# A change to a kernel

A Trainium2 kernel in raw Bass. Each change is traced through the code before it is run; then its result is given, and at the end why.

## The inputs

From the reference program:

~~~python
D_MODEL = 1024
BATCH = 1
SEQ = 512
DEPTH = 2
CTX_LEN = 256
GRID_W = 64
N_BRANCH = 4
BRANCH_W = D_MODEL // N_BRANCH
MLA_HEADS = 4
MLA_NOPE = 64
MLA_ROPE = 32
MLA_V = 64
MLA_Q_LORA = 256
MLA_KV_LORA = 128
ML_HEADS = 4
ML_DH = 64
ML_CONV = 3
ML_CHUNK = 64
GLA_HEADS = 4
GLA_DK = 32
GLA_DV = 64
GLA_RANK = 16
GLA_TAU = 16.0
GLA_CHUNK = 64
DIFF_HEADS = 4
DIFF_DQK = 32
DIFF_DV = 64
ROPE_DIM = 32
ROPE_BASE = 10000.0
Q_BLOCK = 128
N_EXPERTS = 16
EC_CAPACITY = 2
EXPERT_FF = 1408
NEG_BIG = -1e30
EPS = 1e-6
MLA_COLS = (MLA_Q_LORA, MLA_KV_LORA, MLA_ROPE)
ML_COLS = (2 * ML_HEADS * ML_DH, ML_HEADS * ML_DH, ML_HEADS * ML_DH, 2 * ML_HEADS, 2 * ML_HEADS)
GLA_COLS = (GLA_HEADS * GLA_DK, GLA_HEADS * GLA_DK, GLA_HEADS * GLA_DV, GLA_HEADS * GLA_DV, 2 * GLA_RANK)
DIFF_COLS = (DIFF_HEADS * 2 * DIFF_DQK, DIFF_HEADS * 2 * DIFF_DQK, DIFF_HEADS * DIFF_DV)
MIXER_COLS = (sum(MLA_COLS), sum(ML_COLS), sum(GLA_COLS), sum(DIFF_COLS))
N_IN = sum(MIXER_COLS)
~~~

The reference program's inputs, by name, type and shape:

~~~text
x: float32 [1, 512, 1024]
c: float32 [1, 1024]
ctx: float32 [1, 256, 1024]
c_ctx: float32 [1024]
w_ada: float32 [2, 1024, 6144]
b_ada: float32 [2, 6144]
g_mix_pre: float32 [2, 1024]
g_mix_post: float32 [2, 1024]
g_ffn_pre: float32 [2, 1024]
g_ffn_post: float32 [2, 1024]
w_in: float32 [2, 1024, 3024]
g_q_lat: float32 [2, 256]
w_uq: float32 [2, 256, 384]
g_kv_lat: float32 [2, 128]
w_ukv: float32 [2, 128, 512]
w_conv: float32 [2, 3, 512]
b_conv: float32 [2, 512]
b_igate: float32 [2, 2, 4]
b_fgate: float32 [2, 2, 4]
g_mlstm_out: float32 [2, 256]
w_alpha2: float32 [2, 2, 16, 128]
b_alpha: float32 [2, 2, 128]
g_gla_out: float32 [2, 256]
diff_lambda: float32 [2, 4, 32]
g_diff_out: float32 [2, 256]
w_branch: float32 [2, 4, 256, 1024]
w_gate: float32 [2, 1024, 4096]
b_gate: float32 [2, 4096]
w_out: float32 [2, 1024, 1024]
w_router: float32 [2, 1024, 16]
w_e_gate: float32 [2, 16, 1024, 1408]
w_e_up: float32 [2, 16, 1024, 1408]
w_e_down: float32 [2, 16, 1408, 1024]
~~~

## The kernel

This version passes the check below. Parts that the changes do not touch are left out, as marked.

~~~python
import math
from contextlib import ExitStack
import numpy as np
import concourse.bass as bass
from concourse import mybir
F32 = mybir.dt.float32
ALU = mybir.AluOpType
AF = mybir.ActivationFunctionType
AX = mybir.AxisListType
P = 128
D = 1024
KD = D // P
CTX, LAT = 256, 512
T = CTX + LAT
# ... lines 15 to 20 left out
CAP_L, CAP_C = 2 * LAT // NE, 2 * CTX // NE
# ... lines 22 to 24 left out
SLOTS = 3
SLOT = KD * 512
# ... lines 27 to 36 left out
for _L in range(DEPTH):
    for _i, _name in enumerate(layer_pieces(_L)):
# ... lines 39 to 91 left out
        self.eng, self.sems, self.own = eng, sems, own
# ... lines 93 to 102 left out
    def nth(self, name, by=1):
        return self.value(name, by)
# ... lines 105 to 110 left out
def hybrid_layers(nc, I, out, stop=None):
    ctx = ExitStack()
    with ctx:
        def sb(name, cols):
            return ctx.enter_context(nc.sbuf_tensor(name, [P, cols], F32))
# ... lines 116 to 118 left out
        ring = sb("ring", SLOTS * SLOT)
# ... lines 120 to 135 left out
        psum = ctx.enter_context(nc.psum_tensor("psum", [P, 4096], F32))
        banks = [psum[:, i * 512:(i + 1) * 512] for i in range(8)]
# ... lines 138 to 144 left out
        names = ["dve_order", "act_order", "pool_order", "a_done", "a_free", "d_done", "d_free", "x_free", "row_free", "pv_done",
                 "g_done", "g_free", "s_done", "s_free", "t_done", "t_free", "wbr0", "wbr1", "x_saved", "x_back", "ml_stored", "ml_bc0", "ml_bc1", "ml_bc2", "ml_bc3",
# ... lines 147 to 153 left out
        sems = {n: ctx.enter_context(nc.semaphore(n)) for n in names}
        def source(L, name):
            if name[:3] == "ada":
                l, p = divmod(int(name[3:]), PIECES_ADA)
                return 512, I["w_ada"][l, :, 512 * p:512 * (p + 1)]
            if name[:2] == "mg":
                c0 = int(name[2]) * D + int(name[3]) * 512
                return 512, I["w_gate"][L, :, c0:c0 + 512]
            if name[:2] == "wo":
                c0 = int(name[2]) * 512
                return 512, I["w_out"][L, :, c0:c0 + 512]
            i = ("mla0", "ml0", "ml1", "gl0", "gl1", "df0", "df1").index(name)
            c0 = sum(W_IN_SPLIT[:i])
            return W_IN_SPLIT[i], I["w_in"][L, :, c0:c0 + W_IN_SPLIT[i]]
        EXP_W = (512, 512, 512, 512, 384, 384)
        EXP_DOWN = (4, 4, 3)
        def slot(n, w=512, k=KD):
            s = (n % SLOTS) * SLOT
            return ring[:, s:s + k * w].rearrange("p (k n) -> p k n", k=k)
        def run(n, cols):
            s = (n % SLOTS) * SLOT
            return ring[:, s:s + cols]
        w_in = [sems[f"w_in{i}"] for i in range(SLOTS)]
        def landings(n):
            return 16 * (n // SLOTS + 1)
        marks = {}
        rings = {"a": [(0, tuple(range(8)))], "d": [(0, (3, 4, 5))], "g": [(0, (6, 7))], "t": [(0, (6, 7))]}
        def ring_bank(kind, n):
            start, of = [r for r in rings[kind] if r[0] <= n][-1]
            return banks[of[(n - start) % len(of)]]
        def score_bank(maps, i):
            if maps == 2:
# ... lines 186 to 191 stand in the diff
            return list(range(CT if L == DEPTH - 1 else 0, NT))
        def chunks(L):
            return range(CTX if L == DEPTH - 1 else 0, T, 256)
        def unit(L, u):
            n_, r = divmod(u, KD * len(chunks(L)))
            dt, x = divmod(r, len(chunks(L)))
            return n_, dt, chunks(L)[x]
        def branch_units(L):
            return KD * len(chunks(L))
        def ml_quota(L):
            m = (branch_units(L) - ML_GAP - ML_END) // 4
            assert 4 * m + ML_GAP + ML_END == branch_units(L)
            head = [sum(j == k * NT // m for k in range(m)) for j in range(NT)]
            return head * 4
        MG_ROWS = 6
        def xn_first(L):
            return 1 + sum(len(qtiles(l)) + NT for l in range(L))
        ML_GAP, ML_EARLY, ML_END, GL_END, DF_GAP, DF_END = 5, 2, 3, 2, 2, 2
        def gl_quota(L):
            q = [(6, 2, (1, 0, 1, 0, 1, 1)), (4, 2, (1, 0, 1, 0, 1, 1))] if len(chunks(L)) == 3 else \
                [(5, 1, (1, 0, 1, 0)), (3, 1, (1, 0, 1, 0))]
            assert sum(a + b + sum(x) for a, b, x in q) + GL_END == branch_units(L)
            return q
        def item_units(L, i):
            n = branch_units(L)
            return 1 if DF_GAP <= i < n - DF_END else 0
        def area(start, cols):
            assert start + cols <= WORK_W, (start, cols)
            return work[:, start:start + cols]
        def views(spec):
            at, d = 0, {}
            for n, w in spec:
                d[n] = area(at, w)
                at += w
# ... lines 226 to 233 left out
        o = 8 * T
        a_qtm = area(o, NT * 384).rearrange("p (t h c) -> p t h c", t=NT, h=4)
        a_ktm = area(o + NT * 384, NT * 384).rearrange("p (t h c) -> p t h c", t=NT, h=4)
        a_v = area(o + 2 * NT * 384, NT * 256).rearrange("p (t h c) -> p t h c", t=NT, h=4)
        a_kr = area(o + 2 * NT * 384 + NT * 256, NT * 32).rearrange("p (t c) -> p t c", t=NT)
        a_tmp = area(o + 2 * NT * 384 + NT * 256 + NT * 32, 4 * 16 * 16)
        a_P = area(o, 2 * T).rearrange("p (b t) -> p b t", b=2)
        a_PT = area(o + 2 * T, T)
        a_y = area(o + 3 * T, NT * 256).rearrange("p (t c) -> p t c", t=NT)
        a_sc = area(o + 3 * T + NT * 256, NT * 256)
        RAW = 4 * 772
        m_raw = area(0, RAW).rearrange("p (i t) -> p i t", i=4)
        m_W = area(0, 4 * T).rearrange("p (b d t) -> p b d t", b=2, d=2)
        m_qk = area(RAW, 4 * T).rearrange("p (i t) -> p i t", i=4)
        m_v = area(RAW + 4 * T, NT * 4 * 65).rearrange("p (t h c) -> p t h c", t=NT, h=4)
        o = RAW + 4 * T + NT * 260
        m_F = area(o, 2 * T).rearrange("p (d t) -> p d t", d=2)
        m_g = area(o + 2 * T, 2 * T).rearrange("p (d t) -> p d t", d=2)
        m_M = area(o + 4 * T, 2 * T).rearrange("p (d t) -> p d t", d=2)
        o += 6 * T
        m_tmp = area(o, T)
        m_gE = area(o + T, 192)
        m_y = area(o + T + 192, NT * 256).rearrange("p (t c) -> p t c", t=NT)
        m_sc = area(o + T + 192 + NT * 256, NT * 256)
        m_den = small[:, 640:652].rearrange("p (i t) -> p i t", i=2)
        m_bc = [m_sc, area(RAW + 4 * T + NT * 260, 2 * T), area(RAW + 6 * T + NT * 260, 2 * T), area(RAW + 8 * T + NT * 260, 2 * T)]
        m_bc = [x.rearrange("p (d t) -> p d t", d=2) for x in m_bc]
        gI, gF = area(13504, T), area(13504 + T, T)
        g_q, g_k = area(0, T), area(T, T)
        g_lg = area(2 * T, 2 * T).rearrange("p (d t) -> p d t", d=2)
        g_t1, g_t2 = area(4 * T, T), area(5 * T, T)
# ... lines 265 to 271 stand in the diff
        g_y = area(19 * T, NT * 256).rearrange("p (t c) -> p t c", t=NT)
        g_A = (area(21 * T, 512), g_t1[:, 0:512])
        g_sl = area(21 * T + 512, 256)
        g_sc = area(15 * T, NT * 256)
        d_q = area(17 * T, 2 * T).rearrange("p (i t) -> p i t", i=2)
        d_k = area(2 * T, 2 * T).rearrange("p (i t) -> p i t", i=2)
        d_v = area(4 * T, NT * 256).rearrange("p (t h c) -> p t h c", t=NT, h=4)
        d_y = area(6 * T, NT * 256).rearrange("p (t c) -> p t c", t=NT)
        d_sc = area(8 * T, NT * 256)
        d_tm = area(8 * T, NT * 512).rearrange("p (t c) -> p t c", t=NT)
        d_tmp = area(12 * T, 4 * 256)
        d_P = area(12 * T, 4 * T).rearrange("p (b m t) -> p b m t", b=2, m=2)
        d_PT = area(16 * T, T)
        o_y = area(0, NT * D).rearrange("p (t d) -> p t d", t=NT)
        o_junk = area(14 * D, 512)
        o_row = area(14 * D + 512, 2048).rearrange("p (j n) -> p j n", j=2)
        o_diag = area(6 * D, 2048).rearrange("p (j k c) -> p j k c", j=2, k=KD)
        o_x = area(8 * D, NT * D).rearrange("p (t d) -> p t d", t=NT)
        e_xn = area(0, NT * D).rearrange("p (t d) -> p t d", t=NT)
        e_junk = area(6 * D, 1024)
        e_aff = area(6 * D, 96).rearrange("p (t e) -> p t e", t=NT)
        e_pos = area(6 * D + 96, 96).rearrange("p (t e) -> p t e", t=NT)
        e_ys = area(7 * D, 1024)
        e_xs = area(14 * D, KD * CAPS).rearrange("p (k j) -> p k j", k=KD)
        e_hidT = area(14 * D + KD * CAPS, NF * CAPS).rearrange("p (f j) -> p f j", f=NF)
        xr = X.rearrange("p t d -> p (t d)")
        e_affT, e_wk, e_mk, e_cu = (xr[:, i * T:(i + 1) * T] for i in range(4))
        e_sel = xr[:, 0:NT * CAPS].rearrange("p (t j) -> p t j", t=NT)
        e_ta = xr[:, NT * CAPS:NT * (CAPS + 2)].rearrange("p (t c) -> p t c", t=NT)
        e_rows = xr[:, NT * (CAPS + 2):NT * (CAPS + 2) + D]
        e_hid = xr[:, 4 * T:4 * T + FF]
# ... lines 303 to 340 left out
        def _(pe):
            c = Order(pe, sems, None)
            st = {"a": 0, "d": 0, "g": 0, "s": 0, "t": 0, "unit": 0}
            def job(kind):
                n = st[kind]
                start, of = rings[kind][-1]
                if n - start >= len(of):
                    pe.wait_ge(sems[kind + "_free"], n - len(of) + 1)
                st[kind] = n + 1
                return ring_bank(kind, n)
            def ring(kind, of):
                pe.wait_ge(sems[kind + "_free"], st[kind])
                rings[kind].append((st[kind], of))
            def all_free(kind):
                pe.wait_ge(sems[kind + "_free"], st[kind])
# ... lines 356 to 358 left out
            def stir(kind, n):
                start, of = rings[kind][-1]
                if st[kind] - start >= len(of):
                    pe.wait_ge(sems[kind + "_free"], st[kind] - len(of) + 1)
                stir_bank(ring_bank(kind, st[kind]), n)
            def used(n, kind="a"):
                piece_done[n] = (kind + "_done", st[kind])
            def fm(w, c0, M, off, n):
                b = job("a")
# ... lines 368 to 370 left out
            def tm(w, c0, n, t):
                b = job("a")
# ... lines 373 to 375 left out
            def transpose_tiles(kind, src, tiles, rows=P):
                b = job(kind)
                for i, t in enumerate(tiles):
# ... lines 379 to 382 left out
            def norm_transposes(L, xn):
# ... lines 384 to 387 left out
                ring("a", (0, 1, 2))
            def turn_tile(t, xn):
                pe.wait_ge(sems["xn"], c.nth("xn"))
                for kk, kind in enumerate("at"):
                    b = job(kind)
# ... lines 393 to 395 left out
                marks["turned", t] = (st["a"], st["t"])
            def weights(n):
                pe.wait_ge(w_in[n % SLOTS], landings(n))
            def ada_rows(q):
                n = PIECE[0, f"ada{q}"]
                weights(n)
                b = job("a")
                w = slot(n)
                for k in range(KD):
                    at = 32 * (k % 2)
                    ins = pe.matmul(b[at:at + 32, :], s_sc[:, k, :], w[:, k, :], start=(k < 2), stop=(k >= KD - 2))
                ins.then_inc(sems["a_done"], 1)
                used(n)
            def ada_turn(q):
                pe.wait_ge(sems["mrow"], c.nth("mrow"))
                b = job("a")
# ... lines 412 to 415 left out
            def merge_units(L, count):
                for _ in range(count):
                    n_, dt, off = unit(L, st["unit"])
                    st["unit"] += 1
# ... lines 420 to 428 left out
                    b = job("g")
# ... lines 430 to 442 left out
            def mla(L):
# ... lines 444 to 451 left out
                def squares_of(rows, tiles):
                    b = job("a")
# ... lines 454 to 466 left out
                def queries(t):
                    b = job("d")
                    for i in range(2):
                        ins = pe.matmul(b[:, 0:384], a_ql[:, i, t * P:(t + 1) * P], uq[:, i, :], start=(i == 0), stop=(i == 1))
                    ins.then_inc(sems["d_done"], 1)
# ... lines 472 to 474 left out
                b = job("d")
                for t in range(NT):
                    ins = pe.transpose(b[:, t * 32:(t + 1) * 32], a_krf[0:32, t * P:(t + 1) * P], ident[0:32, 0:32])
                ins.then_inc(sems["d_done"], 1)
                for t in first[1:] + [t for t in QT if t < CT]:
                    queries(t)
                for t in range(NT):
                    b = job("a")
# ... lines 483 to 491 left out
                ring("d", (3, 4))
                ring("a", (2, 5))
# ... lines 494 to 498 left out
            def attention(L, items, maps, q, k, p, PT, v):
                def scores(i, it):
                    n = sum(n for _, n in key_pieces(it[1]))
                    if st["s"] >= groups:
                        pe.wait_ge(sems["s_free"], st["s"] - groups + 1)
                    st["s"] += 1
                    b = score_bank(maps, i)
                    for at in range(0, n, 512):
                        ln = min(n - at, 512)
                        for m in range(maps):
                            ins = pe.matmul(b[:, m, at:at + ln], q(it, m), k(it, m, at, ln), start=True, stop=True)
                    ins.then_inc(sems["s_done"], 1)
                def turn(i, it):
# ... lines 512 to 517 left out
                    marks[("T", L, maps, it)] = st["d"]
                def weigh(it):
                    pe.wait_ge(sems["d_free"], st["d"])
                    b = job("d")
# ... lines 522 to 525 left out
                    ins.then_inc(sems["d_done"], 1)
                pe.wait_ge(sems["s_free"], st["s"])
                groups = 3 - maps
                scores(0, items[0])
                if maps == 1:
                    scores(1, items[1])
                for i, it in enumerate(items):
                    if maps == 2:
                        if i + 1 < len(items):
                            scores(i + 1, items[i + 1])
# ... lines 536 to 540 left out
                    if i + 2 < len(items):
                        scores(i + 2, items[i + 2])
# ... lines 543 to 549 left out
                pe.wait_ge(sems["s_free"], st["s"])
                all_free("a")
                all_free("d")
                ring("a", (0, 1, 2))
                ring("d", (3, 4, 5))
            def mlstm(L):
# ... lines 556 to 568 left out
                ring("g", (0, 1, 2))
                merge_units(L, ML_GAP)
                pe.wait_ge(sems["ml_rows"], c.nth("ml_rows"))
                b = job("d")
                for part, src in enumerate((m_g, m_F)):
                    for d in range(2):
                        for t in range(NT):
                            at = part * 96 + (d * NT + t) * 8
                            ins = pe.transpose(b[:, at:at + 8], src[0:8, d, t * P:(t + 1) * P], ident[0:8, 0:8])
                ins.then_inc(sems["d_done"], 1)
                pe.wait_ge(sems["ml_qk"], c.nth("ml_qk"))
                quota = ml_quota(L)
                def products(h, j):
                    hp = (h % 2) * 64
                    for off, n in (QS if j < CT else QS[:1]):
                        b = job("d")
                        pe.matmul(b[:, 0:n], m_qk[hp:hp + 64, 2 + h // 2, j * P:(j + 1) * P],
                                       m_qk[hp:hp + 64, h // 2, off:off + n], start=True, stop=True).then_inc(sems["d_done"], 1)
# ... lines 587 to 600 left out
                            for t in ts:
                                ins = pe.matmul(banks[6 + d][:, t * 65:t * 65 + 65], m_W[:, j % 2, d, t * P:(t + 1) * P],
                                                m_v[:, j, h, :], start=(j == 0 and t == ts[0]),
                                                stop=(j == ml_last(d, t)), skip_group_check=True)
                        ins.then_inc(sems["pv_done"], 1)
                merge_units(L, ML_END)
                finish_transposes(m_y)
                pe.wait_ge(sems["x_free"], c.nth("x_free"))
                ring("g", (6, 7))
            def gla(L):
                n0 = PIECE[L, "gl0"]
                weights(n0)
                w = slot(n0, W_IN_SPLIT[3])
                for off, n in SEG:
                    fm(w, 0, 48, off, n)
                for off, n in QS:
                    fm(w, 48, P, off, n)
                for off, n in SEG:
                    fm(w, 48 + P, P, off, n)
                used(n0)
                weights(n0 + 1)
                w = slot(n0 + 1)
                for t in range(NT):
                    tm(w, 0, 512 if t in QT else 256, t)
                used(n0 + 1)
                all_free("a")
                quota = gl_quota(L)
                wa = pk("w_alpha").rearrange("p (d n) -> p d n", d=2)
                for d in range(2):
                    for off, n in SEG:
# ... lines 631 to 640 stand in the diff
                    pe.wait_ge(sems["d_free"], st["d"])
                    for i in range(11):
                        ch = gla_chunk(d, i)
                        t, r = ch // 2, (ch % 2) * 64
                        b = job("d")
                        pe.matmul(b[:, 0:256], g_ke[r:r + 64, t * P:(t + 1) * P], g_v[r:r + 64, t, :],
                                       start=True, stop=True).then_inc(sems["d_done"], 1)
                        if i == 5:
                            merge_units(L, at_states // 2)
# ... lines 650 to 663 stand in the diff
                        for r in range(2):
                            pe.matmul(b[r * 64:r * 64 + 64, 0:256], g_qd[:, t * P + r * 64:t * P + r * 64 + 64],
                                      g_S[:, 2 * t + r, :], start=True, stop=False, skip_group_check=True)
                        for h in range(4):
                            ins = pe.matmul(b[:, h * 64:h * 64 + 64], g_A[i % 2][:, h * P:(h + 1) * P],
                                            g_v[:, t, h * 64:h * 64 + 64], start=False, stop=True, skip_group_check=True)
# ... lines 670 to 677 stand in the diff
                w = slot(n0)
                for t in range(NT):
                    tm(w, 0, 512, t)
                used(n0)
                weights(n0 + 1)
                w = slot(n0 + 1, 256)
                for t in range(NT):
                    tm(w, 0, 256, t)
                used(n0 + 1)
                merge_units(L, DF_GAP)
                stir("a", 7)
                pe.wait_ge(sems["mla_rope"], c.nth("mla_rope"))
                for i in range(2):
                    for off, n in QS:
                        transpose_tiles("a", lambda t: d_tm[:, t, i * P:(i + 1) * P], seg_tiles(off, n))
                    for off, n in SEG:
                        transpose_tiles("a", lambda t: d_tm[:, t, 256 + i * P:256 + (i + 1) * P], seg_tiles(off, n))
                all_free("a")
                def q(it, m):
                    r = it[0] % 2 * 64 + 32 * m
                    return d_q[r:r + 32, it[0] // 2, it[1] * P:(it[1] + 1) * P]
                def k(it, m, off, n):
                    r = it[0] % 2 * 64 + 32 * m
                    return d_k[r:r + 32, it[0] // 2, off:off + n]
                ring("d", (4, 5))
                attention(L, [(h, t) for h in range(4) for t in QT], 2, q, k, lambda it, b: d_P[:, b, 0, :], d_PT, d_v)
                merge_units(L, DF_END)
                finish_transposes(d_y)
            def merge(L):
                ring("g", (5, 6, 7))
# ... lines 708 to 712 left out
                ring("d", (3, 4, 5))
                st["unit"] = 0
                router = pk("w_router").rearrange("p (k e) -> p k e", k=KD)
                logits = job("d")
                def project(t):
                    for half in range(2):
                        w = slot(PIECE[L, f"wo{half}"])
                        b = job("a")
# ... lines 721 to 723 left out
                def route(t):
# ... lines 725 to 729 left out
                    if t == QT[-1]:
                        ins.then_inc(sems["d_done"], 1)
# ... lines 732 to 734 left out
                for i, t in enumerate(QT):
# ... lines 736 to 749 left out
            def gate_rows(diag):
                for j in range(len(QS)):
                    pe.wait_ge(sems["diag"], c.nth("diag"))
                    for half in range(2):
                        b = job("a")
# ... lines 755 to 757 left out
            def moe(L):
                pe.wait_ge(sems["aff"], c.nth("aff"))
                for off, n in QS:
                    b = job("d")
                    for i, t in enumerate(seg_tiles(off, n)):
                        ins = pe.transpose(b[0:NE, i * P:(i + 1) * P], e_aff[:, t, :], ident)
                    ins.then_inc(sems["d_done"], 1)
                stir("a", 64 if len(QS) == 2 else 44)
                pe.wait_ge(sems["pos"], c.nth("pos"))
                b = job("d")
                for t in QT:
                    ins = pe.transpose(b[:, t * NE:(t + 1) * NE], e_mk[0:NE, t * P:(t + 1) * P], ident[0:NE, 0:NE])
                ins.then_inc(sems["d_done"], 1)
                stir("a", 4)
                pe.wait_ge(sems["a_free"], st["a"])
                pe.wait_ge(sems["d_free"], st["d"])
                pe.wait_ge(sems["t_free"], st["t"])
# ... lines 775 to 793 left out
                def expert(e, last):
# ... lines 795 to 824 left out
                    def down(i):
# ... lines 826 to 830 left out
                        for k in range(kk):
                            f = 4 * i + k
                            at = 4 * i + ((0, 2, 1, 3)[k] if two else k)
                            for half in range(2):
                                lo = 64 * half if two else 0
                                ins = pe.matmul(banks[6 + half][lo:lo + cap, :], e_hidT[:, at, 0:cap], w[:, k, half * 512:half * 512 + 512],
# ... lines 837 to 878 left out
            for L in range(DEPTH):
                SEG, QS, QT = segs(L), segs(L, True), qtiles(L)
# ... lines 881 to 903 left out
            marks["a_total"] = st["a"]
        @block.scalar
        def _(act):
            c = Order(act, sems, "act_order")
            st = {"unit": 0}
            def do(*a, **kw):
                c.seq(act.activation(*a, **kw))
            def copy(dst, src):
                c.seq(act.activation(dst, src, AF.Copy))
            def bank():
                return ring_bank("a", c.n["a_done"] - 1)
            def ada_rows(q):
                act.wait_ge(sems["a_done"], c.nth("a_done"))
                b = bank()
# ... lines 918 to 920 left out
            def ada_turn(q):
                act.wait_ge(sems["a_done"], c.nth("a_done"))
                b = bank()
# ... lines 924 to 928 left out
            def gates(L, count):
                for _ in range(count):
                    n_, dt, off = unit(L, st["unit"])
                    st["unit"] += 1
# ... lines 933 to 942 left out
            def evict_tile(t, s):
                j = 0 if t >= CT else 1
                act.wait_ge(sems["a_done"], c.nth("a_done"))
                b = bank()
# ... lines 947 to 954 left out
            def norm_mod(L, s):
                for k in range(KD):
                    for off, n in SEG:
                        act.wait_ge(sems["a_done"], c.nth("a_done"))
                        b = bank()
# ... lines 960 to 968 left out
            def mla(L):
                def latents(dst, sq, gain, off, n):
                    act.wait_ge(sems["a_done"], c.nth("a_done"))
                    b = bank()
# ... lines 973 to 975 left out
                def roots(i, tiles, width):
                    act.wait_ge(sems["a_done"], c.nth("a_done"))
                    b = bank()
# ... lines 979 to 989 left out
                for off, n in SEG:
                    act.wait_ge(sems["a_done"], c.nth("a_done"))
                    b = bank()
# ... lines 993 to 999 left out
                for t in range(NT):
                    act.wait_ge(sems["a_done"], c.nth("a_done"))
                    b = bank()[:, :].rearrange("p (h c) -> p h c", h=4)
# ... lines 1003 to 1006 left out
                for h in range(4):
                    for off, n in QS:
                        act.wait_ge(sems["a_done"], c.nth("a_done"))
                        b = bank()
                        copy(a_qT[0:96, h, off:off + n], b[0:96, 0:n])
                        act.sem_inc(sems["a_free"], 1)
                    for off, n in SEG:
                        act.wait_ge(sems["a_done"], c.nth("a_done"))
                        b = bank()
# ... lines 1016 to 1019 left out
            def softmax(L, items, maps, p, scale):
                for i, it in enumerate(items):
                    if maps == 1 and L == 0 and i >= 3:
                        ada_step(i - 3)
                    if i >= 2:
                        act.wait_ge(sems["d_done"], marks[("T", L, maps, items[i - 2])])
# ... lines 1026 to 1031 left out
                    act.sem_inc(sems["s_free"], 1)
# ... lines 1033 to 1045 left out
            def mlstm(L):
                for i in range(4):
                    for off, n in (QS if i < 2 else SEG):
                        act.wait_ge(sems["a_done"], c.nth("a_done"))
                        b = bank()
                        at = 1 if off == 0 else 259
                        copy(m_raw[:, i, at:at + n], b[:, 0:n])
                        act.sem_inc(sems["a_free"], 1)
                act.sem_inc(sems["ml_raw"], 1)
                for t in range(NT):
                    act.wait_ge(sems["a_done"], c.nth("a_done"))
                    b = bank()
# ... lines 1058 to 1089 left out
            def gla(L):
                for off, n in SEG:
                    act.wait_ge(sems["a_done"], c.nth("a_done"))
                    b = bank()
# ... lines 1094 to 1096 left out
                for off, n in QS:
                    act.wait_ge(sems["a_done"], c.nth("a_done"))
                    b = bank()
                    copy(g_q[:, off:off + n], b[:, 0:n])
                    act.sem_inc(sems["a_free"], 1)
                for off, n in SEG:
                    act.wait_ge(sems["a_done"], c.nth("a_done"))
                    b = bank()
                    copy(g_k[:, off:off + n], b[:, 0:n])
                    act.sem_inc(sems["a_free"], 1)
                for t in range(NT):
                    act.wait_ge(sems["a_done"], c.nth("a_done"))
                    b = bank()
# ... lines 1110 to 1113 left out
                for d in range(2):
                    for off, n in SEG:
                        act.wait_ge(sems["a_done"], c.nth("a_done"))
                        b = bank()
# ... lines 1118 to 1137 left out
            def diff(L):
# ... lines 1139 to 1141 left out
                for t in range(NT):
                    act.wait_ge(sems["a_done"], c.nth("a_done"))
                    b = bank()
                    copy(d_tm[:, t, :], b[:, :])
                    act.sem_inc(sems["a_free"], 1)
                for t in range(NT):
                    act.wait_ge(sems["a_done"], c.nth("a_done"))
                    b = bank()
# ... lines 1150 to 1153 left out
                for i in range(2):
                    for off, n in QS:
                        act.wait_ge(sems["a_done"], c.nth("a_done"))
                        b = bank()
                        copy(d_q[:, i, off:off + n], b[:, 0:n])
                        act.sem_inc(sems["a_free"], 1)
                    for off, n in SEG:
                        act.wait_ge(sems["a_done"], c.nth("a_done"))
                        b = bank()
# ... lines 1163 to 1166 left out
            def merge(L):
# ... lines 1168 to 1170 left out
                st["unit"] = 0
                for x, t in enumerate(QT):
                    for half in range(2):
                        act.wait_ge(sems["a_done"], c.nth("a_done"))
                        b = bank()
# ... lines 1176 to 1187 left out
            def rows(row):
                for j in range(len(QS)):
                    for half in range(2):
                        act.wait_ge(sems["a_done"], c.nth("a_done"))
                        b = bank()
# ... lines 1193 to 1254 left out
            for L in range(DEPTH):
                SEG, QS, QT = segs(L), segs(L, True), qtiles(L)
# ... lines 1257 to 1281 left out
        def _(dve):
            c = Order(dve, sems, "dve_order")
            st = {"unit": 0}
            S = c.seq
            def bank():
                return ring_bank("d", c.n["d_done"] - 1)
            def tt(o_, a, b, op):
                S(dve.tensor_tensor(o_, a, b, op))
            def ts(o_, a, s1, op0, s2=None, op1=None):
                if op1 is None:
                    S(dve.tensor_scalar(o_, a, s1, None, op0))
                else:
                    S(dve.tensor_scalar(o_, a, s1, s2, op0, op1))
            def copy(o_, a):
                S(dve.tensor_copy(o_, a))
            def stt(o_, a, s, b, op0, op1):
                S(dve.scalar_tensor_tensor(out=o_, in0=a, scalar=s, in1=b, op0=op0, op1=op1))
            def scan(o_, a, b, init, op0, op1):
                S(dve.tensor_tensor_scan(o_, a, b, init, op0, op1))
            def norm_all(xn, src):
# ... lines 1302 to 1305 left out
                S(dve.reciprocal(s_r, s_rt))
# ... lines 1307 to 1309 left out
            def factor(t):
# ... lines 1311 to 1313 left out
                S(dve.reciprocal(s_r[:, t:t + 1], s_rt[:, t:t + 1]))
# ... lines 1315 to 1328 left out
            def diagonals(s, diag):
                for i, (off, n) in enumerate(QS):
# ... lines 1331 to 1338 left out
            def merged(L, count):
                for _ in range(count):
                    n_, dt, off = unit(L, st["unit"])
                    st["unit"] += 1
# ... lines 1343 to 1383 left out
            def attention(L, items, maps, p, PT, y, scale):
                def maxima(i, it):
                    n = sum(n for _, n in key_pieces(it[1]))
                    dve.wait_ge(sems["s_done"], c.nth("s_done"))
                    b = score_bank(maps, i)
                    S(dve.tensor_reduce(s_mx[:, i % 2, 0:maps], b[:, :, 0:n], AX.X, ALU.max))
                    ts(s_nb[:, i % 2, 0:maps], s_mx[:, i % 2, 0:maps], -scale, ALU.mult)
                    dve.sem_inc(sems["att_max"], 1)
                def combine(i, it):
                    n = sum(n for _, n in key_pieces(it[1]))
                    dve.wait_ge(sems["att_p"], c.nth("att_p"))
                    S(dve.reciprocal(s_rs[:, i % 2, 0:maps], s_sum[:, i % 2, 0:maps]))
# ... lines 1396 to 1400 left out
                def turned(it):
                    n = sum(n for _, n in key_pieces(it[1]))
                    for at in range(0, n, 512):
                        ln = min(512, n - at)
                        dve.wait_ge(sems["d_done"], c.nth("d_done"))
                        b = bank()
                        copy(PT[:, at:at + ln], b[:, 0:ln])
                        dve.sem_inc(sems["d_free"], 1)
                def result(i, it):
                    dve.wait_ge(sems["d_done"], c.nth("d_done"))
                    b = bank()
                    o_ = y[:, it[1], it[0] * 64:it[0] * 64 + 64]
                    ts(o_, b[:, 0:64], s_rs[:, i % 2, 0:1], ALU.mult)
                    dve.sem_inc(sems["d_free"], 1)
                maxima(0, items[0])
                combine(0, items[0])
                for i, it in enumerate(items):
# ... lines 1418 to 1425 left out
            def head_norm(y, sc):
# ... lines 1427 to 1431 left out
                S(dve.tensor_reduce(s_hs[:, 0, 0:n], sv, AX.X, ALU.add))
# ... lines 1433 to 1437 left out
                S(dve.reciprocal(s_hs[:, 3, 0:n], s_hs[:, 2, 0:n]))
                tt(yv, yv, s_hs[:, 3, 0:n].unsqueeze(2).to_broadcast([P, n, 64]), ALU.mult)
            def finish(L, br, y, gain, factor=1.0, units=0):
                dve.sem_inc(sems["y_ready"], 1)
                merged(L, units)
                for i in range(2):
                    for off, n in QS:
                        dve.wait_ge(sems["d_done"], c.nth("d_done"))
                        b = bank()
# ... lines 1447 to 1451 left out
                        dve.sem_inc(sems["d_free"], 1)
                dve.sem_inc(sems["branch_done"], 1)
            def mla(L):
                dve.wait_ge(sems["mla_r"], c.nth("mla_r"))
                S(dve.reciprocal(s_lat[:, 0, QT[0]:NT], s_lat[:, 0, QT[0]:NT]))
                def queries(t):
                    dve.wait_ge(sems["d_done"], c.nth("d_done"))
                    b = bank()
                    ts(a_qtm[:, t, :, :], b[:, 0:384].rearrange("p (h c) -> p h c", h=4), s_lat[:, 0, t:t + 1], ALU.mult)
                    dve.sem_inc(sems["d_free"], 1)
# ... lines 1462 to 1465 left out
                S(dve.reciprocal(s_lat[:, 1, :], s_lat[:, 1, :]))
                dve.sem_inc(sems["mla_n"], 1)
                queries(first[0])
                dve.wait_ge(sems["d_done"], c.nth("d_done"))
                b = bank()
                copy(a_kr, b[:, 0:NT * 32].rearrange("p (t c) -> p t c", t=NT))
                dve.sem_inc(sems["d_free"], 1)
# ... lines 1473 to 1486 left out
            def mlstm(L):
                for at, w in ((0, 1), (257, 2), (771, 1)):
                    S(dve.memset(m_raw[:, :, at:at + w], 0.0))
                S(dve.memset(m_v[:, :, :, 64:65], 1.0))
                dve.wait_ge(sems["ml_raw"], c.nth("ml_raw"))
                wc = pk("w_conv").rearrange("p (i j) -> p i j", i=4)
                for i in range(4):
                    for off, n in (QS if i < 2 else SEG):
                        at = 0 if off == 0 else 258
                        tmp = m_tmp[:, 0:n]
                        ts(tmp, m_raw[:, i, at:at + n], wc[:, i, 0:1], ALU.mult, pk("b_conv")[:, i:i + 1], ALU.add)
                        stt(tmp, m_raw[:, i, at + 1:at + 1 + n], wc[:, i, 1:2], tmp, ALU.mult, ALU.add)
                        stt(m_qk[:, i, off:off + n], m_raw[:, i, at + 2:at + 2 + n], wc[:, i, 2:3], tmp, ALU.mult, ALU.add)
# ... lines 1500 to 1507 left out
                for d in range(2):
# ... lines 1509 to 1516 left out
                    for i, (f, x) in enumerate(zip(runs(F_), runs(gF[0:8, :]))):
                        scan(f, one.to_broadcast(list(x.shape)), x, 0.0 if i == 0 else F_[:, 0:1], ALU.mult, ALU.add)
                    tt(g_, gI[0:8, :], F_, ALU.subtract)
                    for i, (m, g) in enumerate(zip(runs(M_), runs(g_))):
# ... lines 1521 to 1525 left out
                dve.wait_ge(sems["d_done"], c.nth("d_done"))
                b = bank()
                copy(m_gE, b[:, 0:192])
                dve.sem_inc(sems["d_free"], 1)
# ... lines 1530 to 1532 left out
                for h in range(4):
                    for j in range(NT):
                        qk = {}
                        for off, n in (QS if j < CT else QS[:1]):
                            dve.wait_ge(sems["d_done"], c.nth("d_done"))
                            qk[1 if off else 0] = bank()
                        dve.wait_ge(sems["ml_mask"], c.nth("ml_mask"))
                        for d in range(2):
                            tiles = ml_tiles(L, d, j)
                            for lat, (lo, hi) in enumerate(((0, CT), (CT, NT))):
# ... lines 1543 to 1545 left out
                                    w = m_W[:, j % 2, d, a:z]
                                    stt(w, qk[lat][:, a - lo * P:z - lo * P], 0.125, w, ALU.mult, ALU.mult)
                        for _ in qk:
                            dve.sem_inc(sems["d_free"], 1)
                        dve.sem_inc(sems["ml_s"], 1)
                        if h + j:
                            merged(L, quota[h * NT + j - 1])
                    dve.wait_ge(sems["pv_done"], (L * 4 + h + 1) * NT)
                    t0, nq = QT[0], len(QT)
                    for d in range(2):
                        acc = banks[6 + d][:, 0:NT * 65].rearrange("p (t c) -> p t c", t=NT)[:, t0:NT, :]
                        e = m_gE[:, 96 + d * 48:96 + d * 48 + 48].rearrange("p (t r) -> p t r", t=NT)[:, t0:NT, 4 * d + h]
                        copy(m_den[:, 1, 0:nq], acc[:, :, 64])
                        stt(m_den[:, 0, 0:nq], m_den[:, 1, 0:nq], -1.0, m_den[:, 1, 0:nq], ALU.mult, ALU.max)
                        tt(m_den[:, 0, 0:nq], m_den[:, 0, 0:nq], e, ALU.max)
                        S(dve.reciprocal(m_den[:, 1, 0:nq], m_den[:, 0, 0:nq]))
                        rb = m_den[:, 1, 0:nq].unsqueeze(2).to_broadcast([P, nq, 64])
                        yv = m_y[:, t0:NT, h * 64:h * 64 + 64]
                        if d == 0:
                            tt(yv, acc[:, :, 0:64], rb, ALU.mult)
                        else:
                            sc = m_tmp[:, 0:nq * 64].rearrange("p (t c) -> p t c", t=nq)
                            tt(sc, acc[:, :, 0:64], rb, ALU.mult)
                            tt(yv, yv, sc, ALU.add)
                    dve.sem_inc(sems["x_free"], 1)
                merged(L, quota[-1])
                head_norm(m_y, m_sc)
                gated(m_y, 1)
                finish(L, 1, m_y, pk("g_ml"), 1.0, ML_END)
            def gated(y, br):
                for t in QT:
# ... lines 1577 to 1583 stand in the diff
                    x = g_lg[:, d, :]
                    ts(x, x, 0.0, ALU.min)
                    tt(x, x, (g_t1, g_t2)[d], ALU.subtract)
                    ts(x, x, 1.0 / 16, ALU.mult)
                merged(L, 2)
                for d in range(2):
                    x = g_lg[:, d, :]
                    xs_ = x if d == 0 else x[:, ::-1]
                    o_ = g_t2 if d == 0 else g_t2[:, ::-1]
                    scan(o_, cc("resets"), xs_, 0.0, ALU.mult, ALU.add)
                    copy(x, g_t2)
                    xc = x.rearrange("p (c l) -> p c l", l=64)
                    end = xc[:, :, 63] if d == 0 else xc[:, :, 0]
                    copy(s_ge[:, d, :], end)
                    t1 = g_t1.rearrange("p (c l) -> p c l", l=64)
                    tt(t1, s_ge[:, d, :].unsqueeze(2).to_broadcast([P, 12, 64]), xc, ALU.subtract)
                    dve.sem_inc(sems["gl_g"], 1)
                    at_start, at_states, at_step = quota[d]
                    dve.wait_ge(sems["gl_e"], c.nth("gl_e"))
                    q0 = QS[-1][0]
# ... lines 1604 to 1611 stand in the diff
                        b = bank()
                        copy(g_ke[:, off:off + n], b[:, 0:n])
                        dve.sem_inc(sems["d_free"], 1)
                    merged(L, at_start - 2 * (d == 0))
                    heads = cc("heads").unsqueeze(2).to_broadcast([P, 4, 64])
                    S(dve.memset(g_S[:, gla_chunk(d, 0), :], 0.0))
                    for i in range(11):
                        a, z = gla_chunk(d, i), gla_chunk(d, i + 1)
                        dve.wait_ge(sems["d_done"], c.nth("d_done"))
                        b = bank()
                        tt(g_sl.rearrange("p (h c) -> p h c", h=4), b[:, 0:256].rearrange("p (h c) -> p h c", h=4), heads, ALU.mult)
                        dve.sem_inc(sems["d_free"], 1)
                        stt(g_S[:, z, :], g_S[:, a, :], s_ge[:, d, a:a + 1], g_sl, ALU.mult, ALU.add)
                        if i == 7:
                            merged(L, at_states // 2)
                    dve.sem_inc(sems["gl_state"], 1)
# ... lines 1628 to 1637 stand in the diff
                        if i + 1 < len(QT):
                            masked(i + 1)
                        merged(L, at_step[i])
                        dve.wait_ge(sems["d_done"], c.nth("d_done"))
                        b = bank()
                        if d == 0:
                            copy(g_y[:, t, :], b[:, 0:256])
                        else:
                            tt(g_y[:, t, :], b[:, 0:256], g_y[:, t, :], ALU.add)
                        dve.sem_inc(sems["d_free"], 1)
                head_norm(g_y, g_sc)
                gated(g_y, 2)
                finish(L, 2, g_y, pk("g_gla"), 1.0, GL_END)
            def diff(L):
                lam0 = 0.8 - 0.6 * math.exp(-0.3 * L)
                lv = pk("lam")
                for i in range(2):
                    tt(s_l[:, 32 * i:32 * i + 32], lv[:, 64 * i:64 * i + 32], lv[:, 64 * i + 32:64 * i + 64], ALU.mult)
                    S(dve.tensor_reduce(s_lam[:, i:i + 1], s_l[:, 32 * i:32 * i + 32], AX.X, ALU.add))
                dve.sem_inc(sems["lam_p"], 1)
                dve.wait_ge(sems["lam_e"], c.nth("lam_e"))
                stt(s_lam[:, 4:5], s_lam[:, 2:3], lam0, s_lam[:, 3:4], ALU.add, ALU.subtract)
                ts(s_lam[:, 5:6], s_lam[:, 4:5], -1.0, ALU.mult)
                dve.wait_ge(sems["mla_tm"], c.nth("mla_tm"))
                for t in range(CT, NT):
                    rope(d_tm[:, t, :].rearrange("p (g c) -> p g c", c=32), t, 16, d_tmp)
                dve.sem_inc(sems["mla_rope"], 1)
                merged(L, DF_GAP)
                attention(L, [(h, t) for h in range(4) for t in QT], 2, lambda b, m: d_P[:, b, m, :], d_PT, d_y, 32 ** -0.5)
                head_norm(d_y, d_sc)
                finish(L, 3, d_y, pk("g_diff"), 1.0 - lam0, DF_END)
            def merge(L):
                diagonals(0, o_diag)
                merged(L, branch_units(L))
                st["unit"] = 0
# ... lines 1673 to 1675 left out
                for i, t in enumerate(QT):
# ... lines 1677 to 1684 left out
            def route(L):
                t0, nq = QT[0], len(QT)
                dve.wait_ge(sems["d_done"], c.nth("d_done"))
                b = bank()
                lg = b[:, t0 * NE:NT * NE].rearrange("p (t e) -> p t e", t=nq)
                S(dve.tensor_reduce(s_soft[:, 0, 0:nq], lg, AX.X, ALU.max))
                a = e_aff[:, t0:NT, :]
                tt(a, lg, s_soft[:, 0, 0:nq].unsqueeze(2).to_broadcast([P, nq, NE]), ALU.subtract)
                dve.sem_inc(sems["d_free"], 1)
                dve.sem_inc(sems["rt_max"], 1)
                dve.wait_ge(sems["rt_exp"], c.nth("rt_exp"))
                S(dve.tensor_reduce(s_soft[:, 0, 0:nq], a, AX.X, ALU.add))
                S(dve.reciprocal(s_soft[:, 1, 0:nq], s_soft[:, 0, 0:nq]))
                tt(a, a, s_soft[:, 1, 0:nq].unsqueeze(2).to_broadcast([P, nq, NE]), ALU.mult)
                dve.sem_inc(sems["aff"], 1)
                for off, n in QS:
                    dve.wait_ge(sems["d_done"], c.nth("d_done"))
                    b = bank()
                    copy(e_affT[0:NE, off:off + n], b[0:NE, 0:n])
                    dve.sem_inc(sems["d_free"], 1)
                for off, n in QS:
# ... lines 1706 to 1708 left out
                    for r in range(cap // 8):
                        S(dve.max(s_top[0:NE, r, :], wk))
                        if r + 1 < cap // 8:
                            S(dve.match_replace(wk, s_top[0:NE, r, :], wk, -1.0))
                    low = s_top[0:NE, cap // 8 - 1, 7:8]
                    ts(mk, v, low, ALU.is_gt)
                    S(dve.tensor_reduce(s_cnt[0:NE, 0:1], mk, AX.X, ALU.add))
# ... lines 1716 to 1724 left out
                dve.wait_ge(sems["d_done"], c.nth("d_done"))
                b = bank()
                copy(e_pos[:, t0:NT, :], b[:, t0 * NE:NT * NE].rearrange("p (t e) -> p t e", t=nq))
                dve.sem_inc(sems["d_free"], 1)
            def moe(L):
                route(L)
                t0, nq = QT[0], len(QT)
                S(dve.memset(e_sel, 0.0))
# ... lines 1733 to 1753 left out
                def tokens():
                    dve.wait_ge(sems["rows_t"], c.nth("rows_t"))
                    for off, n in QS:
                        j, at, cp = (0, 0, CAP_L) if off else (1, CAP_L, CAP_C)
                        for q in range(2):
                            tt(e_xs[:, 4 * q:4 * q + 4, at:at + cp],
                               banks[2 + q][:, 0:4 * cap].rearrange("p (k j) -> p k j", k=4)[:, :, at:at + cp],
                               s_A[:, 1, j, 4 * q:4 * q + 4].unsqueeze(2).to_broadcast([P, 4, cp]), ALU.mult)
                        x = e_xs[:, :, at:at + cp]
# ... lines 1763 to 1825 left out
            S(dve.memset(s_sc, 0.0))
            dve.sem_inc(sems["sc_zero"], 1)
            dve.wait_ge(sems["x_in"], 48)
            S(dve.memset(s_hs, 1.0))
            S(dve.memset(s_ms, 1.0))
            for L in range(DEPTH):
                SEG, QS, QT = segs(L), segs(L, True), qtiles(L)
# ... lines 1833 to 1846 left out
        def _(pool):
            c = Order(pool, sems, "pool_order")
            def moe(L):
# ... lines 1850 to 1855 left out
                for i, t in enumerate(range(t0, NT)):
# ... lines 1857 to 1889 left out
                for i, t in enumerate(range(t0, NT)):
# ... lines 1891 to 1924 left out
        def _(sp):
# ... lines 1926 to 1945 left out
            for L in range(DEPTH):
                for name in layer_pieces(L):
                    stream(L, name)
                    if name == "ml1" and L:
                        for i, t in enumerate(range(CT, NT)):
# ... lines 1951 to 1995 left out
            for i, t in enumerate(range(CT, NT)):
# ... lines 1997 to 2079 left out
    I = {k: np.ascontiguousarray(v) for k, v in inputs.items()}
# ... lines 2081 to 2096 left out
~~~

## The check

Each version is built for the chip and then run in the instruction-level simulator with its race detector on. The run must end, and the outputs must be finite and agree with the reference within bounds. A version can fail by a data race, a semaphore race, a deadlock, NaN or inf, wrong values, a read of memory that it has not written, or a refusal by the build. The simulator fills memory that was never written with NaN and refuses most reads of bytes that still belong to an earlier tile. The race detector takes semaphore waits and drains, with what follows from them, as order. Queue order serves between TensorE's matmuls and transposes, except in the row-tile case below; on another engine it does not order a compute instruction's write after an earlier compute instruction's read, whatever the distance. It also counts as data races, when nothing orders them, two engines on one PSUM bank and 32-partition quadrant, reads included; two matmuls from different row tiles of one tiling mode into one bank and quadrant; and two Pool instructions in which different Q7 cores both read or both write the same 16 partitions, the cores being counted from each operand's start partition. A wait on an engine's compute instruction covers its earlier compute instructions. Most reads of SBUF or PSUM bytes last written under another tensor's name are refused, padding included.

## Change 1, to the kernel above

~~~diff
--- before.py
+++ after.py
@@ -186,6 +186,9 @@
                 return psum[:, 0:2048].rearrange("p (m t) -> p m t", m=2)
             at = (0, 6)[i % 2]
             return psum[:, at * 512:at * 512 + T].unsqueeze(1)
+        def gla_scores(i):
+            at = i % 2 * P
+            return psum[:, 0:2048].rearrange("p (h c) -> p h c", h=4)[:, :, at:at + P]
         def segs(L, queries=False):
             return [(CTX, LAT)] if (L == DEPTH - 1 and queries) else [(CTX, LAT), (0, CTX)]
         def qtiles(L):
@@ -265,7 +268,6 @@
         g_a = area(6 * T, 2 * T).rearrange("p (d t) -> p d t", d=2)
         g_qd = area(6 * T, T)
         g_ki = area(7 * T, T)
-        g_qm = area(8 * T, 4 * T).rearrange("p (h t) -> p h t", h=4)
         g_ke = area(12 * T, T)
         g_v = area(13 * T, NT * 256).rearrange("p (t c) -> p t c", t=NT)
         g_S = area(15 * T, 12 * 256).rearrange("p (c n) -> p c n", c=12)
@@ -631,10 +633,12 @@
                         b = job("a")
                         pe.matmul(b[:, 0:n], wa[0:16, d, :], g_a[0:16, d, off:off + n], start=True, stop=True).then_inc(sems["a_done"], 1)
                 all_free("a")
-                ring("g", (6, 7, 0, 1, 2))
                 for d in range(2):
                     at_start, at_states, at_step = quota[d]
+                    pe.wait_ge(sems["s_free"], st["s"])
+                    ring("g", (6, 7, 0, 1, 2))
                     merge_units(L, at_start)
+                    ring("d", (3, 4, 5))
                     pe.wait_ge(sems["gl_ops"], c.nth("gl_ops"))
                     for off, n in SEG:
                         transpose_tiles("d", lambda t: g_t1[:, t * P:(t + 1) * P], seg_tiles(off, n))
@@ -650,14 +654,21 @@
                     merge_units(L, at_states - at_states // 2)
                     stir("g", 8)
                     pe.wait_ge(sems["gl_state"], c.nth("gl_state"))
-                    def scores(t):
-                        b = job("d")
-                        pe.matmul(b[:, :].rearrange("p (h c) -> p h c", h=4), g_ki[:, t * P:(t + 1) * P],
-                                       g_qm[:, :, t * P:(t + 1) * P], start=True, stop=True).then_inc(sems["d_done"], 1)
-                    scores(QT[0])
+                    ring("g", (6, 7))
+                    ring("d", (4, 5))
+                    def scores(i, t):
+                        if i >= 2:
+                            pe.wait_ge(sems["s_free"], st["s"] - 1)
+                        st["s"] += 1
+                        for h in range(4):
+                            r = slice(32 * h, 32 * h + 32)
+                            ins = pe.matmul(gla_scores(i)[:, h, :], g_ki[r, t * P:(t + 1) * P], g_qd[r, t * P:(t + 1) * P],
+                                            start=True, stop=True)
+                        ins.then_inc(sems["s_done"], 1)
+                    scores(0, QT[0])
                     for i, t in enumerate(QT):
                         if i + 1 < len(QT):
-                            scores(QT[i + 1])
+                            scores(i + 1, QT[i + 1])
                         merge_units(L, at_step[i])
                         pe.wait_ge(sems["gl_att"], c.nth("gl_att"))
                         b = job("d")
@@ -670,8 +681,8 @@
                         ins.then_inc(sems["d_done"], 1)
                 merge_units(L, GL_END)
                 stir("g", 6)
+                ring("d", (3, 4, 5))
                 finish_transposes(g_y)
-                ring("g", (6, 7))
             def diff(L):
                 n0 = PIECE[L, "df0"]
                 weights(n0)
@@ -1577,7 +1588,6 @@
                     tt(y[:, t, :], y[:, t, :], YT[:, br % 2, t // 3, (t % 3) * 256:(t % 3) * 256 + 256], ALU.mult)
             def gla(L):
                 quota = gl_quota(L)
-                S(dve.memset(g_qm, 0.0))
                 dve.wait_ge(sems["gl_in"], c.nth("gl_in"))
                 dve.wait_ge(sems["gl_l"], c.nth("gl_l"))
                 for d in range(2):
@@ -1604,8 +1614,6 @@
                     tt(g_t1, g_t1, g_k, ALU.mult)
                     tt(g_ki, g_t2, g_k, ALU.mult)
                     stt(g_qd[:, q0:T], g_q[:, q0:T], 32 ** -0.5, g_lg[:, d, q0:T], ALU.mult, ALU.mult)
-                    for h in range(4):
-                        copy(g_qm[32 * h:32 * h + 32, h, q0:T], g_qd[32 * h:32 * h + 32, q0:T])
                     dve.sem_inc(sems["gl_ops"], 1)
                     for off, n in SEG:
                         dve.wait_ge(sems["d_done"], c.nth("d_done"))
@@ -1628,10 +1636,9 @@
                     merged(L, at_states - at_states // 2)
                     mask = cc(("m_fwd", "m_bwd")[d]).unsqueeze(1).to_broadcast([P, 4, P])
                     def masked(i):
-                        dve.wait_ge(sems["d_done"], c.nth("d_done"))
-                        b = bank()
-                        tt(g_A[i % 2].rearrange("p (h c) -> p h c", h=4), b[:, :].rearrange("p (h c) -> p h c", h=4), mask, ALU.mult)
-                        dve.sem_inc(sems["d_free"], 1)
+                        dve.wait_ge(sems["s_done"], c.nth("s_done"))
+                        tt(g_A[i % 2].rearrange("p (h c) -> p h c", h=4), gla_scores(i), mask, ALU.mult)
+                        dve.sem_inc(sems["s_free"], 1)
                         dve.sem_inc(sems["gl_att"], 1)
                     masked(0)
                     for i, t in enumerate(QT):
~~~

### Trace

1. The diff, hunk by hunk.
- Hunk 1: new `gla_scores(i)`, a view of `psum[:, 0:2048]` as [128, 4, 512], columns `at:at + P` with `at = i % 2 * P`. It touches banks 0 to 3.
- Hunk 2: the SBUF view `g_qm` is removed.
- Hunk 3 (PE): the "g" ring switch to (6, 7, 0, 1, 2) moves inside the `d` loop behind a wait on `s_free`. `ring("d", (3, 4, 5))` follows `merge_units(L, at_start)`.
- Hunk 4 (PE): "g" becomes (6, 7) and "d" becomes (4, 5). `scores` issues four K=32 matmuls into `gla_scores(i)` and uses `s_free` and `s_done`.
- Hunk 5 (PE): `ring("d", (3, 4, 5))` is placed before `finish_transposes`, and the closing `ring("g", (6, 7))` is removed.
- Hunks 6 and 7 (DVE): the memset of `g_qm` and the four copies into it are removed.
- Hunk 8 (DVE): `masked` waits on `s_done`, reads `gla_scores(i)` and increments `s_free`.

2. Geometry of `gla_scores`. With h=4 over 2048 columns, c is 512, so head h is exactly bank h. Even i takes columns 0 to 127 of each of banks 0 to 3, and odd i takes columns 128 to 255 of the same four banks. Both buffers span all 128 partitions, so all four quadrants. The two halves differ in address but not in bank or quadrant.

3. Are the new matmul operands legal? For head h, `g_ki[r, ...]` and `g_qd[r, ...]` both start at partition 32h (0, 32, 64, 96), with K=32, M=128 and N=128. The Trainium skill, "TensorE: Matmul & The Clock Gate", allows row tile positions at these four starts when both operands start there. The output is 128 fp32 columns inside one bank, with `start=True, stop=True`, so nothing accumulates and clearing the bank's bits harms no open group. Whether this builder accepts a start at 96 is left open here, and nothing is concluded from it.

4. Do different row tiles meet in one bank? Within one `scores` call, row tile 32h writes bank h only, and across calls bank h always receives row tile 32h. Earlier writers of banks 0 to 2 were "g" jobs, freed by the wait in `ring("g", (6, 7))`. Bank 3's were "d" jobs, freed by the wait in `ring("d", (4, 5))`. Both waits stand before `scores(0, QT[0])`, which closes this question.

5. Who writes the moved read `g_qd`? DVE's `stt(g_qd[:, q0:T], ...)` with `q0 = QS[-1][0]`: 0 in layer 0, 256 in layer 1, where QT is 2 to 5 and the columns read start at 256. The write precedes `dve.sem_inc(sems["gl_ops"], 1)`, and PE waits on `gl_ops` earlier in the same `d` trip. The rewrite for d=1 follows DVE's wait on the last `d_done` of d=0, which covers PE's earlier score matmuls. The removed memset and copies carried only `S` ordering, no cross-engine wait.

6. Semaphore counts for `s_done` and `s_free`. Let s0 be `st["s"]` on entry. Attention ends with `pe.wait_ge(sems["s_free"], st["s"])`, so `s_free` equals s0. Layer 0, d=0, QT = 0 to 5:
- `scores(0)`: no wait, `st["s"]` = s0+1, `s_done` reaches s0+1.
- Loop i=0, `scores(1)`: `i >= 2` is false, no wait, `st["s"]` = s0+2.
- Loop i=1, `scores(2)`: waits `s_free >= s0+1`, which is `masked(0)` finished.
- Loop i=2, `scores(3)`: waits `s_free >= s0+2`, which is `masked(1)` finished.
- Loop i=4, `scores(5)`: waits `s_free >= s0+4`, which is `masked(3)` finished.
DVE makes six waits through `c.nth("s_done")` and six increments of `s_free`, so the counts balance at s0+6. The wait at the top of d=1 is met after `masked(5)`. No cycle appears: each `masked(i)` needs only `s_done` number i+1, issued without waiting on `masked(i)`.

7. Does anything order `masked(0)` against `scores(1)`? DVE passes `dve.wait_ge(sems["s_done"], c.nth("s_done"))` at s0+1 and runs `tt(g_A[0]..., gla_scores(0), mask, ALU.mult)`, reading columns 0 to 127 of banks 0 to 3 on all partitions. On PE, `scores(0, QT[0])` is followed directly by `scores(1, QT[1])`, with no instruction between them. Those four matmuls write columns 128 to 255 of banks 0 to 3. PE has not waited on `s_free` or `gl_att` for `masked(0)`: the `gl_att` wait comes after `scores(i + 1)` and `merge_units`. DVE has not waited for `s_done` s0+2 before its read. Neither access is ordered before the other. The Trainium skill, "PSUM — Partial Sum Buffer", states that a TensorE write and a VectorE read on one bank and quadrant collide even at disjoint columns, and that guarding must go by bank and quadrant rather than by address. The check counts this pairing as a data race. The old code avoided it because each `job("d")` took a whole bank from the ring.

8. Later trips. In loop i=1, PE issues `scores(2)` after `gl_att` number 1 and `s_free >= s0+1`, both of which cover `masked(0)` only. DVE runs `masked(1)` in its loop i=0, reading columns 128 to 255 while `scores(2)` writes columns 0 to 127 of the same banks. The pattern `scores(i+1)` against `masked(i)` repeats up to `scores(5)` against `masked(4)`, then again for d=1 and for layer 1. Only the last `masked` has no concurrent score write.

9. Ring bookkeeping. `ring_bank` picks the last entry with start at most n. For d=0, `ring("d", (3, 4, 5))` waits `d_free >= st["d"]`, which earlier phases satisfied. For d=1 it needs DVE's last result copy of d=0, which precedes DVE's `merged` calls of d=1. During the step loop "d" is (4, 5) and "g" is (6, 7), disjoint from banks 0 to 3. `ring("g", (6, 7))` waits for `g_free` to reach `st["g"]`; DVE's `merged(L, at_states - at_states // 2)` follows the `gl_state` increment and does not depend on later PE work in the printed lines. The bodies of `merge_units`, `gates` and `merged` are partly left out.

10. End of `gla`. `ring("d", (3, 4, 5))` returns bank 3 after a `d_free` wait for the last result copy, which on DVE follows the last `masked` through the `S` chain. "g" is already (6, 7), so the removed closing switch leaves the same ring for `diff`, whose "a" jobs in banks 0 to 2 come after that same wait.

11. Values. Per head, the product contracts 32 rows of `g_ki` with the same 32 rows of `g_qd`, which equals the old 128-row product against the zero-padded `g_qm`. The layout [p, h, c] handed to `g_A` is unchanged.

12. Weighing. Operands, counts, rings and values show no fault in the printed lines. The unordered pair of step 7 is present on every schedule, because no wait links `scores(1)` with `masked(0)` and they share banks 0 to 3 in all quadrants. It is first met in layer 0, d=0, of `gla`. The forecast is a data race, reported as a PSUM bank conflict between TensorE and VectorE.

Verdict before the run: it fails with a data race (chance of passing: 4 in 100).

### Result

The version failed with a data race.

~~~text
PsumBankConflict: PSUM bank conflict (core 0): DVE READ(psum) and the earlier PE WRITE(psum) both use PSUM bank 0, partitions 0-31, and nothing orders them: the earlier instruction is PE instruction #1564 and engine DVE is only synchronized with PE instructions through #1563.
Prior Instruction I-2059 :  PE Matmult out=[dt.float32@psum_set+128:[[4096, 128], [1, 128]]] in=[dt.float32@work_set+4736:[[16896, 32], [1, 128]], dt.float32@work_set+5504:[[16896, 32], [1, 128]]] start_tensor_calc=True stop_tensor_calc=True tile_size=(32, 128) tile_position=(0, 0) 
Current Instruction I-13099 : DVE TensorTensor wait:S[s_done]>=25 out=[dt.float32@work_set+16128:[[16896, 128], [1, 512]]] in=[dt.float32@psum_set:[[4096, 128], [512, 4], [1, 128]], dt.float32@const_set+256:[[2509, 128], [0, 4], [1, 128]]] op=AluOpType.mult  update:S[dve_order]++1
~~~

## Trying a fix

Step 7 already found this fault: PE instruction #1564 is the first matmul of `scores(1)`, at `psum_set+128`. DVE's `masked(0)`, released at `s_done` 25, is synchronized only through #1563. A repair must make every `scores` call wait for the preceding `masked`; here the four row tiles take four banks, so two buffers in separate banks cannot fit beside "d" and "g".

~~~diff
--- before.py
+++ after.py
@@ -658,6 +658,5 @@
                     ring("d", (4, 5))
                     def scores(i, t):
-                        if i >= 2:
-                            pe.wait_ge(sems["s_free"], st["s"] - 1)
+                        pe.wait_ge(sems["s_free"], st["s"])
                         st["s"] += 1
                         for h in range(4):
~~~

Each `scores(i + 1)` now starts after `masked(i)` has incremented `s_free`, and `masked(i + 1)` still waits for its own `s_done`, so banks 0 to 3 have one user at a time. No cycle arises: `masked(i)` needs only scores already issued. For i=0 the count is already met by attention or the wait at the top of the `d` loop. The remaining risk is a hidden fault in the ring switches or in left-out users of `s_done`, likely small. Chance of passing: 85 in 100.

The patched version passed the check.

The run confirms that waiting for each read before the next write removes the conflict in the simulator; the patched version was not run on a chip. The patch cures the fault and gives up the overlap of `scores(i + 1)` with `masked(i)`; the second column half remains but no longer buys anything. That the increment of `s_free` comes after the finished read rests on the left-out body of `c.seq`; the pass bears it out for the simulator. "A repair must make every `scores` call wait" is too strong: what is needed is that no write to banks 0 to 3 is unordered with a DVE read there.

## Why change 1 failed

The rule that decides is the check's own, and the Trainium skill, "PSUM — Partial Sum Buffer", gives it for the hardware: order between two engines is owed per bank and quadrant, not per address. Before the change, consecutive "d" jobs took different banks, and `job` waited on `d_free` before reusing one. On a chip, overlap in time raises a collision error, and the reader mostly gets wrong data (not run).

The trace in hindsight. Step 7 decided it, with the geometry from step 2. Step 4 closed its question too early: it named only "g" jobs as earlier writers of banks 0 to 2, but `stir("g", 8)` uses the next bank of the ring (6, 7, 0, 1, 2) without counting as a job, so the `g_free` wait in `ring("g", (6, 7))` does not count it. The body of `stir_bank` is left out, and the patched version keeps the call and passes.

Step 3 left open whether the builder accepts operands starting at partition 96; the build succeeded, and the patched version keeps the same `slice(32 * h, 32 * h + 32)`. Steps 5, 9 and 10 rested partly on left-out lines (`c.seq`, `merge_units`, `merged`). The patched version leaves the ring switches and the `g_qd` write untouched, which settles them and step 11 for the simulator. The counts of step 6 also carry over: one increment of `s_done` and one of `s_free` per call remain, and only the wait changed: it now stands before every call and asks for one count more. Step 8's later pairs are the same fault, not reported by the run; the wait in the patched version covers them too.

To carry over. When a change double-buffers matmul outputs in PSUM by column offset, work out the bank and quadrant of each buffer. If they share both, check that waits or drains, directly or through what follows from them, order every TensorE write to one buffer against another engine's read or write of the other, first trips included.
